# A change to a kernel

A Trainium2 kernel in Tile. Each change is traced through the code before it is run; then its result is given, and at the end why.

## The inputs

From the reference program:

~~~python
D_MODEL = 1024
BATCH = 1
SEQ = 256
DEPTH = 1
CHUNK = 64
N_META = 16
BLOCK = math.gcd(N_META, CHUNK)
N_MIXERS = 2
N_LAYERS_A = (DEPTH + N_MIXERS - 1) // N_MIXERS
N_LAYERS_B = DEPTH // N_MIXERS
EPS = 1e-6
D_FF = 2816
A_HEADS = 8
A_DK = D_MODEL // 2 // A_HEADS
A_DV = D_MODEL // A_HEADS
A_CONV = 4
A_QK = A_HEADS * A_DK
A_V = A_HEADS * A_DV
A_COLS = 2 * A_QK + 2 * A_V + 2 * A_HEADS
B_HEADS = 8
B_DK = 128
B_DV = D_MODEL // B_HEADS
B_F = B_HEADS * B_DK
B_I = B_HEADS * B_DV
B_COLS = 2 * B_F + 2 * B_I
DEPTH_2 = 2
N_A_LAYERS = DEPTH_2 // 2
N_B_LAYERS = DEPTH_2 - N_A_LAYERS
NEG_INF = -1e30
GDN_QK_HEADS = 8
GDN_V_HEADS = 16
GDN_HEAD_DIM = 128
GDN_QK_DIM = GDN_QK_HEADS * GDN_HEAD_DIM
GDN_V_DIM = GDN_V_HEADS * GDN_HEAD_DIM
GDN_CONV_DIM = 2 * GDN_QK_DIM + GDN_V_DIM
GDN_IN_DIM = GDN_CONV_DIM + GDN_V_DIM + 2 * GDN_V_HEADS
GDN_CONV_WIDTH = 4
GDN_CHUNK = 64
SWA_Q_HEADS = 16
SWA_KV_HEADS = 4
SWA_GROUP = SWA_Q_HEADS // SWA_KV_HEADS
SWA_WINDOW = 128
def setup_inputs(seed=0):
    out = dict(first_inputs(seed))
    for name, value in second_inputs(seed + 1).items():
        if name != "x":
            out[name + "_2"] = value
    return out
def setup_inputs(seed=0):
    import zlib
    import numpy as np
    out = dict(_drawn_inputs(seed))
    spreads = {}
    factors = {'a_conv_b': 3.451,
     'a_norm_w_2': 4.205,
     'a_out_norm_w_2': 6.774,
     'kv_norm_w_2': 8.0,
     'b_norm_w_2': 8.0,
     'b_sinks_2': 197.091,
     'ffn_norm_w_2': 4.184,
     'ffn_conv_b_2': 4.063,
     'final_norm_w_2': 22.533,
     'rel_bias_table_2': 3.201}
    for name, (base, spread) in spreads.items():
        noise = np.random.default_rng([zlib.crc32(name.encode()), seed]).standard_normal(out[name].shape)
        drawn = base * np.exp(spread * noise) if base else spread * noise
        out[name] = jnp.asarray(drawn.astype(out[name].dtype))
    for name, factor in factors.items():
        out[name] = (out[name] * factor).astype(out[name].dtype)
    return out
~~~

## The kernel

This version passes the check below. Parts that the changes do not touch are left out, as marked.

~~~python
import math
from contextlib import ExitStack, contextmanager
import numpy as np
import concourse.bass as bass
import concourse.tile as tile
from concourse import mybir
from concourse._compat import with_exitstack
F32 = mybir.dt.float32
F32R = mybir.dt.float32r
I32 = mybir.dt.int32
AF = mybir.ActivationFunctionType
ALU = mybir.AluOpType
AX = mybir.AxisListType
PSUM = bass.MemoryType.PSUM
DRAM = bass.MemoryType.DRAM
D = 1024
KD = 8
NM = 16
SEQ = 256
TT = NM + SEQ
KF = 22
EPS = 1e-6
NEG = -1e30
G_COL = 0
AC_W = 96
AC_B = AC_W + 32
GC_W = AC_B + 8
FC_W = GC_W + 128
FC_B = FC_W + 2 * 132
WO_C = FC_B + 88
NCOL = WO_C + 1
LOOK = 3
K_ID = 0
K_TRI = 128
K_ML = 256
K_GD = 512
K_LV = 640
NKC = K_LV + 64
class Weave:
    def __init__(self, pe):
        self.pe, self.now = pe, 0.0
        self.done, self.fillers, self.chains, self.active, self.delayed = set(), [], [], [], []
    def mark(self, *name):
        self.done.add(name)
    def later(self, gen, lat):
        self.delayed.append([self.now + lat, gen])
    def step(self):
        while self.fillers:
            try:
                r = next(self.fillers[0])
            except StopIteration:
                self.fillers.pop(0)
                return True
            if r is None:
                self.now += self.pe
                return True
            return False
        return False
    def advance(self, c, pool):
        try:
            cost, lat = next(c[1])
            self.now += cost
            c[0] = self.now + lat
        except StopIteration:
            pool.remove(c)
    def need(self, name):
        while name not in self.done:
            ready = [c for c in self.delayed if c[0] <= self.now]
            if ready:
                self.advance(ready[0], self.delayed)
            elif not self.step():
                self.now = min(c[0] for c in self.delayed)
    def run(self, conc):
        while self.chains or self.active or self.delayed or self.fillers:
            for c in list(self.chains):
                if len(self.active) < conc and all(d in self.done for d in c[0]):
                    self.active.append([self.now, c[1]])
                    self.chains.remove(c)
            pick = None
            for pool in (self.delayed, self.active):
                for c in pool:
                    if pick is None and c[0] <= self.now:
                        pick = (c, pool)
            if pick is not None:
                self.advance(*pick)
            elif not self.step():
                wait = [c[0] for c in self.delayed + self.active]
                self.now = min(wait) if wait else self.now
@with_exitstack
def stack_kernel(ctx, tc, w, xt, cols, rows, gw, baw, rel, kc, kb, out, dbg=None, stop=None):
    nc = tc.nc
    V, S, P_, T_ = nc.vector, nc.scalar, nc.gpsimd, nc.tensor
    const = ctx.enter_context(tc.tile_pool(name="const", bufs=1))
    wraw = ctx.enter_context(tc.tile_pool(name="wraw", bufs=4))
    wspl = ctx.enter_context(tc.tile_pool(name="wspl", bufs=5))
    act_p = ctx.enter_context(tc.tile_pool(name="act", bufs=1))
    wk = ctx.enter_context(tc.tile_pool(name="wk", bufs=2))
    sm = ctx.enter_context(tc.tile_pool(name="sm", bufs=2))
    pp = ctx.enter_context(tc.tile_pool(name="pp", bufs=1, space=PSUM))
    rot = [0]
    def ps_mm(tag=None):
        if tag is None:
            rot[0] += 1
            tag = "st" if rot[0] % 3 == 0 else "mm"
        return pp.tile([128, 512], F32, name=tag, tag=tag, bufs=2 if tag == "st" else 4)
    def ps_ax():
        return pp.tile([128, 512], F32, name="ax", tag="ax", bufs=2)
    state = {"next": 0, "half": {}, "extra": None, "end": 0}
    NH = 2 * w.shape[0]
    def in_extra(u):
        return state["extra"] is not None and u < state["end"] and u % 8 in (1, 4, 7)
    def load_half(u, raw=None):
        if raw is None:
            raw = wraw.tile([128, 1024], F32, name="raw", tag="raw")
            nc.sync.dma_start(out=raw, in_=w[u // 2, :, (u % 2) * 1024:(u % 2) * 1024 + 1024])
        pool = state["extra"] if in_extra(u) else wspl
        hi = pool.tile([128, 1024], F32R, name="whi", tag="whi")
        lo = pool.tile([128, 1024], F32R, name="wlo", tag="wlo")
        for c in ((0, 512), (512, 1024)):
            S.copy(hi[:, c[0]:c[1]], raw[:, c[0]:c[1]])
        for c in ((0, 512), (512, 1024)) if u == 0 else ((0, 1024),):
            V.tensor_tensor(out=lo[:, c[0]:c[1]], in0=raw[:, c[0]:c[1]], in1=hi[:, c[0]:c[1]].bitcast(F32),
                            op=ALU.subtract)
        state["half"][u] = (hi, lo, pool)
    @contextmanager
    def more_weights(first, tiles):
        with tc.tile_pool(name="wx", bufs=3) as pool:
            state["extra"], state["end"] = pool, (first + tiles) // 8
            yield
            state["extra"] = None
    def ahead(cur, want):
        while state["next"] < NH and state["next"] <= want:
            u = state["next"]
            extra = in_extra(u)
            live = [v for v in range(cur, u) if state["half"][v][2] is (state["extra"] if extra else wspl)]
            if u > cur and len(live) >= (3 if extra else 5):
                break
            load_half(u)
            state["next"] += 1
    def wtile(base, i):
        t = base + i
        hf = t // 8
        ahead(hf, hf + LOOK)
        hi, lo, _ = state["half"][hf]
        c = (t % 8) * 128
        return hi[:, c:c + 128], lo[:, c:c + 128]
    h = act_p.tile([128, KD, TT], F32, name="h")
    xh = act_p.tile([128, KD, TT], F32R, name="xh")
    xl = act_p.tile([128, KD, TT], F32R, name="xl")
    colt = const.tile([128, NCOL], F32, name="colt")
    kct = const.tile([128, NKC], F32, name="kct")
    rowt = const.tile([128, 64], F32, name="rowt")
    nc.sync.dma_start(out=h[:, 0:2, :], in_=xt[:, 0:2, :])
    nc.scalar.dma_start(out=colt[:, 0:96], in_=cols[:, 0:96])
    raw0 = wraw.tile([128, 1024], F32, name="raw", tag="raw")
# ... lines 156 to 164 left out
    ones = const.tile([128, 128], F32, name="ones")
    V.memset(ones, 1.0)
    epsc = const.tile([128, 2], F32, name="epsc")
    V.memset(epsc[:, 0:1], EPS)
    V.memset(epsc[:, 1:2], 4.0 * EPS)
    dm0 = const.tile([128, 1], F32, name="dm0")
    S.activation(out=dm0, in_=epsc[:, 0:1], func=AF.Silu)
    def after(first, then):
        tc.add_manual_dep(then.ins, first.ins.name,
                          mybir.DependencyInfo(mybir.DependencyClass.NoSync, mybir.DependencyReason.DATA),
                          reason="order")
    lastsilu = [None]
    background = []
    def gcol(i, k):
        return colt[:, G_COL + i * 8 + k:G_COL + i * 8 + k + 1]
    def mm3(ps, wt, x, first, last):
        hi, lo = wt
        xhh, xll = x
        T_.matmul(ps, hi, xhh, start=first, stop=False)
        T_.matmul(ps, hi, xll, start=False, stop=False)
        T_.matmul(ps, lo, xhh, start=False, stop=last)
    def proj_m(base, m, kt, rhs, T, tag=None):
        ps = ps_mm(tag)[:, :T]
        for k in range(kt):
            mm3(ps, wtile(base, m * kt + k), rhs(k), k == 0, k == kt - 1)
        return ps
    def proj(base, nm, kt, rhs, T, evac, group=0, mid=None):
        m = 0
        if group:
            pss = [ps_mm()[:, :T] for _ in range(group)]
            for k in range(kt):
                xhh, xll = rhs(k)
                wts = [wtile(base, k * group + j) for j in range(group)]
                for j in range(group):
                    T_.matmul(pss[j], wts[j][0], xhh, start=(k == 0), stop=False)
                for j in range(group):
                    T_.matmul(pss[j], wts[j][1], xhh, start=False, stop=False)
                for j in range(group):
                    T_.matmul(pss[j], wts[j][0], xll, start=False, stop=(k == kt - 1))
            if mid is not None:
                mid()
            for j in range(group):
                evac(j, pss[j])
            m = group
        for m in range(m, nm):
            evac(m, proj_m(base, m, kt, rhs, T))
    def rsqrt_dve(v, n, pool):
        y = pool.tile([128, n], F32, name="rq_y")
        t = pool.tile([128, n], F32, name="rq_t")
# ... lines 214 to 223 left out
    class Norm:
        def __init__(self, T, pe=False):
            self.T = T
            self.pe = [ps_ax(), ps_ax()] if pe else None
            self.acc = wk.tile([128, TT], F32, name="acc", tag="acc", bufs=2)
            self.n = 0
        def add(self, src, warm=True):
            a = self.acc[:, :self.T]
            if self.pe is not None:
                sq = wk.tile([128, TT], F32, name="sq", tag="sq", bufs=3)
                S.activation(out=sq[:, :self.T], in_=src, func=AF.Square)
                for i in range(2):
                    T_.matmul(self.pe[i][:, 0:1], sq[:, i * 128:i * 128 + 128], ones[:, 0:1],
                              start=self.n == 0, stop=self.n == KD - 1)
                a = sq
            elif self.n == 0:
                S.activation(out=a, in_=src, func=AF.Square)
            else:
                sq = wk.tile([128, TT], F32, name="sq", tag="sq", bufs=3)
                S.activation(out=sq[:, :self.T], in_=src, func=AF.Square)
                if self.n < KD - 1:
                    V.tensor_tensor(out=a, in0=a, in1=sq[:, :self.T], op=ALU.add)
                else:
                    self.last = sq
            self.n += 1
            if self.n == 4 and warm:
                d = sm.tile([128, 1], F32, name="dmy", tag="dmy")
                S.activation(out=d, in_=a[:, 0:1], func=AF.Sqrt)
        def finish(self, half=False, act=True):
            T = self.T
            offs = (0, NM, NM + 128) if T == TT else (0, 128)
            n = len(offs)
            c = 4.0 if half else 1.0
            sd = sm.tile([128, 3], F32, name="sd", tag="sd")
            if self.pe is not None:
                for i in range(n):
                    V.tensor_scalar(out=sd[:, i:i + 1], in0=self.pe[i][:, 0:1], scalar1=c / D, scalar2=c * EPS,
                                    op0=ALU.mult, op1=ALU.add)
            else:
                pa = ps_ax()
                for i, o in enumerate(offs):
# ... lines 265 to 272 left out
            if act:
                S.activation(out=sd[:, :n], in_=sd[:, :n], func=AF.Sqrt)
                rt = sm.tile([128, 3], F32, name="rt", tag="rt", bufs=3)
                V.reciprocal(rt[:, :n], sd[:, :n])
            else:
                rt = rsqrt_dve(sd[:, :n], n, sm)
            pb = ps_ax()
            for i, o in enumerate(offs):
                wd = NM if (T == TT and i == 0) else 128
                T_.matmul(pb[:, o:o + wd], rt[:, i:i + 1].to_broadcast([128, 128]), ident[:, :wd],
                          start=True, stop=True)
            rb = wk.tile([128, TT], F32, name="rb", tag="rb", bufs=2)
# ... lines 285 to 287 left out
    def prep(k, gi, t0):
        hk = h[:, k, t0:]
        S.activation(out=xh[:, k, t0:], in_=hk, func=AF.Identity, scale=gcol(gi, k))
        V.scalar_tensor_tensor(out=xl[:, k, t0:], in0=hk, scalar=gcol(gi, k),
                               in1=xh[:, k, t0:].bitcast(F32), op0=ALU.mult, op1=ALU.subtract)
    def prep_full(k, gi, t0, rb):
        hk = h[:, k, t0:]
        T = TT - t0
        xn = wk.tile([128, TT], F32, name="xn", tag="sq", bufs=3)
        V.scalar_tensor_tensor(out=xn[:, :T], in0=hk, scalar=gcol(gi, k), in1=rb[:, :T],
                               op0=ALU.mult, op1=ALU.mult)
        S.copy(xh[:, k, t0:], xn[:, :T])
        V.tensor_tensor(out=xl[:, k, t0:], in0=xn[:, :T], in1=xh[:, k, t0:].bitcast(F32), op=ALU.subtract)
    def rescale(gi, t0, rb):
        for k in range(KD):
            prep_full(k, gi, t0, rb)
    def xrhs(t0):
        return lambda k: (xh[:, k, t0:], xl[:, k, t0:])
    def split(dh, dl, src):
        S.copy(dh, src)
        V.tensor_tensor(out=dl, in0=src, in1=dh.bitcast(F32), op=ALU.subtract)
    def done(name):
        if dbg is not None and name in dbg:
            nc.sync.dma_start(out=dbg[name], in_=h)
        return stop == name
    def down(base, kt, rhs, T, t0, post, fin, group=0):
        if post is None:
            def evac(m, ps):
                V.tensor_tensor(out=h[:, m, t0:], in0=ps, in1=h[:, m, t0:], op=ALU.add)
                fin(m)
# ... lines 318 to 321 left out
        with tc.tile_pool(name="yg", bufs=1) as yp:
            yg = yp.tile([128, KD, TT], F32, name="yg")
            def evac(m, ps):
                nrm.add(ps)
                S.activation(out=yg[:, m, :T], in_=ps, func=AF.Identity, scale=gcol(gi, m))
            proj(base, KD, kt, rhs, T, evac, group)
            _, rb = nrm.finish(half)
            for m in range(KD):
                t = wk.tile([128, TT], F32, name="t1", tag="t1", bufs=2)
                V.tensor_tensor(out=t[:, :T], in0=yg[:, m, :T], in1=(nrm.pb if m < 2 else rb)[:, :T], op=ALU.mult)
                V.tensor_tensor(out=h[:, m, t0:], in0=h[:, m, t0:], in1=t[:, :T], op=ALU.add)
                fin(m)
    def ffn(base, T, t0, rb, conv, post, fin, group=4, gi=None):
        with tc.tile_pool(name="hid", bufs=1) as hp, more_weights(base, 66 * KD):
            hh = hp.tile([128, KF, T], F32R, name="hh")
            hl = hp.tile([128, KF, T], F32R, name="hl")
            pend = {}
            def evac(m, ps):
# ... lines 340 to 342 left out
                t = wk.tile([128, TT], F32, name="fu", tag=f"fu{m % 2}", bufs=3 - m % 2)[:, :T]
                if conv is None:
                    V.tensor_tensor(out=t, in0=ps, in1=rb[:, :T], op=ALU.mult)
                else:
                    c = j + KF * (m % 2)
                    wc = lambda tap: colt[:, FC_W + conv * 132 + tap * 44 + c:FC_W + conv * 132 + tap * 44 + c + 1]
                    if m < group:
                        zr = wk.tile([128, TT], F32, name="zr", tag="sq", bufs=3)[:, :T]
# ... lines 351 to 357 left out
                if m % 2 == 0:
                    S.activation(out=t, in_=t, func=AF.Silu)
                    pend[j] = t
                else:
                    s = pend.pop(j)
                    V.tensor_tensor(out=t, in0=s, in1=t, op=ALU.mult)
                    split(hh[:, j, :], hl[:, j, :], t)
            proj(base, 2 * KF, KD, xrhs(t0), T, evac, group=group, mid=None if gi is None else lambda: rescale(gi, t0, rb))
            down(base + 2 * KF * KD, KF, lambda k: (hh[:, k, :], hl[:, k, :]), T, t0, post, fin, 2)
    base = 0
# ... lines 368 to 382 left out
    def fin(m):
        prep(m, 2, 0)
        if m == KD - 1:
            for k in range(KD):
                n1.add(h[:, k, :])
    ffn(base, TT, 0, rb, None, (1, True), fin, group=0)
    base += 66 * KD
    _, rb = n1.finish()
    if done("ffn1"):
        return
    def lnsig(x, n, pool, dep=None):
        a = pool.tile([128, n], F32, name="lg_a")
        V.scalar_tensor_tensor(out=a, in0=x, scalar=-1.0, in1=x, op0=ALU.mult, op1=ALU.max)
        e = pool.tile([128, n], F32, name="lg_e")
        ins = S.activation(out=e, in_=a, func=AF.Exp, scale=-1.0)
        if dep is not None:
            after(dep, ins)
        V.tensor_scalar(out=a, in0=e, scalar1=2.0, scalar2=None, op0=ALU.add)
        V.reciprocal(a, a)
        y = pool.tile([128, n], F32, name="lg_y")
# ... lines 403 to 410 left out
    def fin(m):
        prep(m, 4, NM)
        if m == KD - 1:
            for k in range(KD):
                n2.add(h[:, k, NM:])
    with tc.tile_pool(name="ml", bufs=1) as mp, tc.tile_pool(name="mw", bufs=2) as mq, more_weights(base, 32 * KD):
        qk = mp.tile([128, 8, TT], F32, name="qk")
        va = mp.tile([128, 3, 8, 130], F32, name="va")
        hh = mp.tile([128, 8, SEQ], F32R, name="mhh")
        hl = mp.tile([128, 8, SEQ], F32R, name="mhl")
        P_.memset(va[:, :, :, 128:130], 1.0)
        gwt = mp.tile([128, KD, 16], F32, name="gwt")
        nc.gpsimd.dma_start(out=gwt, in_=gw)
        gwh = mp.tile([128, KD, 16], F32R, name="gwh")
        gwl = mp.tile([128, KD, 16], F32R, name="gwl")
        split(gwh, gwl, gwt)
        def ev_qk(m, ps):
            c = (4, 5, 6, 7, 0, 1, 2, 3)[m]
            zr = wk.tile([128, TT], F32, name="zr", tag="fu0", bufs=3)
            V.tensor_tensor(out=zr, in0=ps, in1=rb, op=ALU.mult)
            wc = lambda tap: colt[:, AC_W + tap * 8 + c:AC_W + tap * 8 + c + 1]
            y = wk.tile([128, TT], F32, name="cy", tag="fu1", bufs=2)
            S.activation(out=y, in_=zr, func=AF.Identity, scale=wc(3), bias=colt[:, AC_B + c:AC_B + c + 1])
            for d in (1, 2, 3):
                V.scalar_tensor_tensor(out=y[:, d:], in0=zr[:, :TT - d], scalar=wc(3 - d), in1=y[:, d:],
                                       op0=ALU.mult, op1=ALU.add)
            lastsilu[0] = S.activation(out=qk[:, c, :], in_=y, func=AF.Silu)
        def ev_v(m, ps):
            vr = wk.tile([128, TT], F32, name="vr", tag="fu0", bufs=3)
            V.tensor_tensor(out=vr, in0=ps, in1=rb, op=ALU.mult)
            pt = ps_ax()
            T_.transpose(pt[:, 0:128], vr[:, NM:NM + 128], ident)
            T_.transpose(pt[:, 128:256], vr[:, NM + 128:], ident)
            T_.transpose(pt[:16, 256:384], vr[:, 0:NM], ident)
            S.copy(va[:, 1:3, m, 0:128], pt[:, 0:256].rearrange("p (a b) -> p a b", a=2))
            S.copy(va[:16, 0, m, 0:128], pt[:16, 256:384])
        proj(base, 4, KD, xrhs(0), TT, ev_v, group=4)
        def vp(m):
            ev_v(m, proj_m(base, vpos[m], KD, xrhs(0), TT))
        def kqp(m):
            ev_qk(m, proj_m(base, kqpos[m], KD, xrhs(0), TT))
# ... lines 452 to 454 left out
        g_sb = mp.tile([128, 3, 16], F32, name="g_sb")
# ... lines 456 to 458 left out
        gr = mp.tile([16, TT], F32, name="gr")
# ... lines 460 to 467 left out
        fx = mp.tile([128, 24], F32, name="fx")
        V.tensor_copy(fx.rearrange("p (a b) -> p a b", a=3), g_sb[:, :, 8:16])
        lg = lnsig(fx, 24, mp)
        lf = mp.tile([128, 3, 8], F32, name="lf")
# ... lines 472 to 483 left out
        F_ = mp.tile([128, 2, 8], F32, name="F_")
        V.tensor_copy(F_, psf[:, 8:24].rearrange("p (a b) -> p a b", a=2))
        G_ = mp.tile([128, 3, 8], F32, name="G_")
# ... lines 487 to 496 left out
        gt = mp.tile([8, TT], F32, name="gt")
        V.tensor_copy(gt, pst[:8, :TT])
        mt = mp.tile([8, TT], F32, name="mt")
# ... lines 500 to 505 left out
        M_ = mp.tile([128, 2, 8], F32, name="M_")
        V.tensor_copy(M_, psm[:, 0:16].rearrange("p (a b) -> p a b", a=2))
        wms, wxs, pns, ogs = {}, {}, {}, {}
        def exp_after(ins):
            after(lastsilu[0], ins)
        def sc(hd):
# ... lines 512 to 519 left out
            wx = mq.tile([128, 384], F32, name="wx", tag="wx", bufs=3)
# ... lines 521 to 525 left out
            wm = mq.tile([16, 256], F32, name="wm", tag="wm", bufs=3)
# ... lines 527 to 533 left out
        def num(hd):
# ... lines 535 to 542 left out
            dn = sm.tile([128, 2], F32, name="dn", tag="dn")
# ... lines 544 to 547 left out
            hb = mq.tile([128, 2, 128], F32, name="hb", tag="hb")
# ... lines 549 to 551 left out
        def fin_head(hd):
            hb = pns.pop(hd)
            pt = ps_ax()
            for i in range(2):
                T_.transpose(pt[:, i * 128:i * 128 + 128], hb[:, i, :], ident)
            y = mq.tile([128, 256], F32, name="my", tag="my")
            V.scalar_tensor_tensor(out=y, in0=ogs.pop(hd), scalar=1.0, in1=pt[:, 0:256], op0=ALU.add, op1=ALU.mult)
            split(hh[:, hd, :], hl[:, hd, :], y)
        def ogp(m):
            ps = proj_m(base, ogpos[m], KD, xrhs(NM), SEQ)
            t = wk.tile([128, TT], F32, name="ot", tag="fu0", bufs=3)
            V.tensor_tensor(out=t[:, :SEQ], in0=ps, in1=rb[:, NM:], op=ALU.mult)
            og = mq.tile([128, SEQ], F32, name="og", tag="og", bufs=6)
            S.activation(out=og, in_=t[:, :SEQ], func=AF.Tanh, scale=0.5)
            ogs[m] = og
# ... lines 567 to 569 left out
        em = mp.tile([128, 2, 8], F32, name="em")
        V.tensor_tensor(out=em, in0=F_, in1=M_, op=ALU.add)
        exp_after(S.activation(out=em, in_=em, func=AF.Exp, scale=-1.0))
# ... lines 573 to 578 left out
                ogp(4 + i // 2)
            if i + 2 < 8:
                sc(i + 2)
            if i:
                fin_head(i - 1)
        fin_head(7)
        base += 24 * KD
        down(base, 8, lambda k: (hh[:, k, :], hl[:, k, :]), SEQ, NM, (3, False), fin, group=4)
        base += 8 * KD
    if done("ml"):
        return
    _, rb = n2.finish()
    gdr = ctx.enter_context(tc.tile_pool(name="gdr", bufs=1, space=DRAM))
    ud = [gdr.tile([128, 16, 128], F32, name=f"ud{i}") for i in range(2)]
    xyd = [gdr.tile([128, 16, 256], F32, name=f"xyd{i}") for i in range(2)]
    def zero(i, j):
        nc.gpsimd.dma_start(out=xyd[i][:, 2 * j:2 * j + 2, :].rearrange("p a (b c) -> p (a b) c", c=128),
                            in_=ml_mask[:, 128:256].unsqueeze(1).to_broadcast([128, 4, 128]))
    background[:] = [lambda i=i, j=j: zero(i, j) for i in range(2) for j in range(8)]
    n3 = []
    def fin(m):
        prep(m, 6, NM)
        if m == 0:
            n3.append(Norm(SEQ, True))
        n3[0].add(h[:, m, NM:])
    ffn(base, SEQ, NM, rb, None, (5, True), fin)
    base += 66 * KD
    if done("ffn2"):
        return
    _, rb = n3[0].finish()
    n4 = Norm(SEQ)
    with tc.tile_pool(name="gd", bufs=1) as gp, tc.tile_pool(name="gw", bufs=2) as gq:
        def unit():
            return gp.tile([128, SEQ], F32, name="u1k", tag="u1k", bufs=58)
        def unit_r():
            return gp.tile([128, SEQ], F32R, name="u1k", tag="u1k", bufs=58)
        Vn = gp.tile([128, 2, 16, 128], F32, name="Vn")
        bat = unit()
        nc.gpsimd.dma_start(out=bat, in_=baw.rearrange("p a b -> p (a b)"))
        bah, bal = unit_r(), unit_r()
        split(bah, bal, bat)
        bah = bah.rearrange("p (a b) -> p a b", a=KD)
        bal = bal.rearrange("p (a b) -> p a b", a=KD)
        r16 = [gp.tile([128, 4, 128], F32, name=f"R16_{i}") for i in range(2)]
        for r in r16:
            P_.memset(r, 0.0)
        pss = ps_mm("mm")
        qT, kT = {}, {}
        def conv4(c, ps, scaled=True):
            if not scaled:
                zr = wk.tile([128, TT], F32, name="zr", tag="sq", bufs=3)[:, :SEQ]
                V.tensor_tensor(out=zr, in0=ps, in1=rb[:, :SEQ], op=ALU.mult)
                ps = zr
            wc = lambda tap: colt[:, GC_W + tap * 32 + c:GC_W + tap * 32 + c + 1]
            y = wk.tile([128, TT], F32, name="gy", tag="fu0", bufs=3)[:, :SEQ]
            S.activation(out=y, in_=ps, func=AF.Copy, scale=wc(3))
            for d in (1, 2, 3):
                V.scalar_tensor_tensor(out=y[:, d:], in0=ps[:, :SEQ - d], scalar=wc(3 - d), in1=y[:, d:],
                                       op0=ALU.mult, op1=ALU.add)
            return y
        fill = Weave(pe=0.32)
        def ev_qk(m, ps):
            y = conv4((m + 8) % 16, ps, m >= 4)
            dst = unit()
            (kT if m < 8 else qT)[m % 8] = dst
            lastsilu[0] = S.activation(out=dst, in_=y, func=AF.Silu)
            sq = wk.tile([128, TT], F32, name="sq", tag="sq", bufs=3)
            S.activation(out=sq[:, :SEQ], in_=dst, func=AF.Square)
            fill.later(sumsq(m, sq), 4.5)
        def sumsq(m, sq):
            for i in range(2):
                T_.matmul(pss[:, i * 16 + m:i * 16 + m + 1], sq[:, i * 128:i * 128 + 128], ones[:, 0:1],
                          start=True, stop=True)
            fill.mark("q", m)
            yield 0.43, 0.0
        def qkp(m):
            ps = ps_mm()[:, :SEQ]
            for k in range(KD):
                mm3(ps, wtile(base, m * KD + k), xrhs(NM)(k), k == 0, k == KD - 1)
                yield
            ev_qk(m, ps)
        def vp(m):
            ps = ps_mm(None if m < 8 else "st")[:, :SEQ]
            b0 = base + (128 + m * KD if m < 8 else 192 + (2 + m) * KD)
            for k in range(KD):
                mm3(ps, wtile(b0, k), xrhs(NM)(k), k == 0, k == KD - 1)
                yield
            y = conv4(16 + m, ps)
            if m < 8:
                lastsilu[0] = S.activation(out=y, in_=y, func=AF.Silu)
            else:
                t = wk.tile([128, TT], F32, name="vs", tag="fu1", bufs=2)[:, :SEQ]
                S.activation(out=t, in_=y, func=AF.Tanh, scale=0.5)
                V.scalar_tensor_tensor(out=y, in0=t, scalar=1.0, in1=y, op0=ALU.add, op1=ALU.mult)
            if m == 7:
                fill.mark("v7")
            fill.later(vt(m, y), 4.5)
        def vt(m, y):
            pt = ps_ax()
            for i in range(2):
                T_.transpose(pt[:, i * 128:i * 128 + 128], y[:, i * 128:i * 128 + 128], ident)
            for i in range(2):
                S.activation(out=Vn[:, i, m, :], in_=pt[:, i * 128:i * 128 + 128], func=AF.Copy,
                             scale=(nk if m < 8 else nkh)[:, i, m // 2:m // 2 + 1])
            fill.mark("v", m)
            yield 0.43, 0.0
        bar = gp.tile([32, SEQ], F32, name="bar")
        bab = gp.tile([128, 2, 32], F32, name="bab")
        def gates():
            psb = ps_ax()
            for k in range(KD):
                mm3(psb[:32, :SEQ], (bah[:, k, :], bal[:, k, :]), xrhs(NM)(k), k == 0, k == KD - 1)
            S.copy(bar, psb[:32, :SEQ])
            yield 2.6, 2.0
            pbt = ps_ax()
            for i in range(2):
                T_.transpose(pbt[:, i * 32:i * 32 + 32], bar[:, i * 128:i * 128 + 128], ident[:32, :32])
            V.tensor_copy(bab, pbt[:, 0:64].rearrange("p (a b) -> p a b", a=2))
            yield 0.2, 0.0
            fill.mark("b")
        ssk = gp.tile([128, 2, 8], F32, name="ssk")
        nq2 = gp.tile([128, 2, 8], F32, name="nq2")
        nk = gp.tile([128, 2, 8], F32, name="nk")
        nkh = gp.tile([128, 2, 8], F32, name="nkh")
        rk2 = gp.tile([128, 2, 8], F32, name="rk2")
        ax_ = gp.tile([128, 2, 16], F32, name="ax_")
        ea = gp.tile([128, 16], F32, name="ea")
        gg = gp.tile([128, 2, 16], F32, name="gg")
        bt = gp.tile([128, 2, 16], F32, name="bt")
        cc = gp.tile([128, 2, 16], F32, name="cc")
        cn = gp.tile([128, 2, 16], F32, name="cn")
        gc = gp.tile([128, 2, 16], F32, name="gc")
        gx = gp.tile([128, 16], F32, name="gx")
        def ex(*args, **kw):
            after(lastsilu[0], S.activation(*args, **kw))
        def norms():
            psv = pss[:, 0:32].rearrange("p (a b) -> p a b", a=2)
            V.tensor_scalar(out=ssk, in0=psv[:, :, 0:8], scalar1=EPS, scalar2=None, op0=ALU.add)
            V.tensor_scalar(out=nq2, in0=psv[:, :, 8:16], scalar1=EPS, scalar2=4.0 * 128.0 * EPS,
                            op0=ALU.add, op1=ALU.mult)
            sskf = ssk.rearrange("p a b -> p (a b)")
            rk = rsqrt_dve(sskf, 16, gp)
            V.tensor_tensor(out=nk.rearrange("p a b -> p (a b)"), in0=sskf, in1=rk, op=ALU.mult)
            V.tensor_scalar(out=nkh, in0=nk, scalar1=0.5, scalar2=None, op0=ALU.mult)
            V.reciprocal(rk2.rearrange("p a b -> p (a b)"), sskf)
            fill.mark("n")
            yield 0.0, 0.0
        def gates2():
            V.tensor_tensor(out=ax_, in0=bab[:, :, 16:32],
                            in1=rowt[:, 16:32].unsqueeze(1).to_broadcast([128, 2, 16]), op=ALU.add)
            axf = ax_.rearrange("p a b -> p (a b)")
            lg = lnsig(axf, 32, gp, lastsilu[0])
            V.tensor_scalar(out=axf, in0=axf, scalar1=0.0, scalar2=None, op0=ALU.max)
            V.scalar_tensor_tensor(out=axf, in0=lg, scalar=2.0, in1=axf, op0=ALU.mult, op1=ALU.add)
            ex(out=ea, in_=rowt[:, 32:48], func=AF.Exp)
            V.scalar_tensor_tensor(out=gg, in0=ax_, scalar=-1.0, in1=ea.unsqueeze(1).to_broadcast([128, 2, 16]),
                                   op0=ALU.mult, op1=ALU.mult)
            ex(out=bt, in_=bab[:, :, 0:16], func=AF.Exp, scale=-1.0)
            btf = bt.rearrange("p a b -> p (a b)")
            V.tensor_scalar(out=btf, in0=btf, scalar1=1.0, scalar2=None, op0=ALU.add)
            V.reciprocal(btf, btf)
            for i in range(2):
                V.tensor_tensor(out=cc[:, i, :].rearrange("p (a b) -> p a b", b=2),
                                in0=bt[:, i, :].rearrange("p (a b) -> p a b", b=2),
                                in1=rk2[:, i, :].unsqueeze(2).to_broadcast([128, 8, 2]), op=ALU.mult)
            V.tensor_scalar(out=cn, in0=cc, scalar1=-1.0, scalar2=None, op0=ALU.mult)
            yield 0.0, 4.0
            pgc = ps_ax()
            for i in range(2):
                T_.matmul(pgc[:, i * 16:i * 16 + 16], tri, gg[:, i, :], start=True, stop=True)
            T_.matmul(pgc[:, 32:48], ones, gg[:, 0, :], start=True, stop=True)
            V.tensor_copy(gc, pgc[:, 0:32].rearrange("p (a b) -> p a b", a=2))
            V.tensor_tensor(out=gx, in0=pgc[:, 32:48], in1=gc[:, 0, :], op=ALU.subtract)
            yield 0.3, 1.0
            fill.mark("g")
        N21, A, zs, hhs, hls = {}, {}, {}, {}, {}
        def diag(t, n):
            return [bass.AP(tensor=t.tensor, offset=t.offset + (256 * 8 * n + n) * a,
                            ap=[[8 * n, 16], [128 * n, 16], [1, n]]) for a in range(8)]
        def zp(m):
            ps = ps_mm("st")[:, :SEQ]
            b0 = base + 192 + (m if m < 10 else m + 8) * KD
            for k in range(KD):
                mm3(ps, wtile(b0, k), xrhs(NM)(k), k == 0, k == KD - 1)
                yield
            t = wk.tile([128, TT], F32, name="zt", tag="fu1", bufs=2)[:, :SEQ]
            S.activation(out=t, in_=ps, func=AF.Tanh, scale=0.5)
            z = unit()
            V.scalar_tensor_tensor(out=z, in0=t, scalar=1.0, in1=ps, op0=ALU.add, op1=ALU.mult)
            zs[m] = z
            fill.mark("z", m)
        def stage1(q8):
            kt, qt = kT.pop(q8), qT.pop(q8)
            pk = ps_mm("mm")
            T_.matmul(pk[:, 0:256], kt[:, 0:128], kt, start=True, stop=True)
            T_.matmul(pk[:, 256:384], kt[:, 128:256], kt[:, 128:256], start=True, stop=True)
            pq = ps_mm("mm")
            T_.matmul(pq[:, 0:256], kt[:, 0:128], qt, start=True, stop=True)
            T_.matmul(pq[:, 256:384], kt[:, 128:256], qt[:, 128:256], start=True, stop=True)
            U, A[q8], N21[q8] = [unit(), unit()], [unit(), unit(), unit()], unit()
            for j in range(2):
                vh = 2 * q8 + j
                pg = ps_ax()
                for i in range(2):
                    T_.matmul(pg[:, i * 128:i * 128 + 128], gc[:, i, vh:vh + 1].to_broadcast([128, 128]), ident,
                              start=True, stop=True)
                dc = gq.tile([128, 384], F32, name="dc", tag="dc", bufs=2)
                for i in range(2):
                    V.scalar_tensor_tensor(out=dc[:, i * 256:i * 256 + 128], in0=pg[:, i * 128:i * 128 + 128],
                                           scalar=gc[:, i, vh:vh + 1], in1=gd_mask, op0=ALU.subtract, op1=ALU.min)
                ex(out=dc[:, 128:256], in_=pg[:, 128:256], func=AF.Exp, bias=gx[:, vh:vh + 1])
                dv = dc.rearrange("p (a b) -> p a b", a=3)[:, 0:3:2, :]
                ex(out=dv, in_=dv, func=AF.Exp)
                for i in range(2):
                    V.scalar_tensor_tensor(out=U[j][:, i * 128:i * 128 + 128], in0=pk[:, i * 256:i * 256 + 128],
                                           scalar=cn[:, i, vh:vh + 1], in1=dc[:, i * 256:i * 256 + 128],
                                           op0=ALU.mult, op1=ALU.mult)
                c0 = 4 * (q8 % 4) + 2 * j
                nc.sync.dma_start(out=ud[q8 // 4][:, c0:c0 + 2, :], in_=U[j])
                V.tensor_tensor(out=N21[q8][:, j * 128:j * 128 + 128], in0=pk[:, 128:256], in1=dc[:, 128:256],
                                op=ALU.mult)
                V.tensor_tensor(out=A[q8][j], in0=pq[:, 0:256], in1=dc[:, 0:256], op=ALU.mult)
                V.tensor_tensor(out=A[q8][2][:, j * 128:j * 128 + 128], in0=pq[:, 256:384], in1=dc[:, 256:384],
                                op=ALU.mult)
                yield 1.06, 1.5
        def front(hf):
            for q8 in range(4 * hf, 4 * hf + 4):
                yield from stage1(q8)
            fill.mark("s", hf)
        def invert(hf):
            B = gp.tile([128, 16, 16], F32, name="B", tag="B", bufs=1)
            for a, src in enumerate(diag(ud[hf], 16)):
                (nc.gpsimd if a % 2 else nc.sync).dma_start(out=B[16 * a:16 * a + 16], in_=src)
            Z = gp.tile([128, 16, 16, 2], F32, name="Zs", tag="Zs", bufs=1)
            X, Y = Z[:, :, :, 0], Z[:, :, :, 1]
            P_.memset(Z, 0.0)
            P_.memset(Z.rearrange("p a b t -> p (a b t)")[:, 0:512:34], 1.0)
            yield 0.0, 9.0
            for i in range(1, 16):
                t = gp.tile([128, 15, 15], F32, name="tmp", tag="tmp", bufs=1)
                V.tensor_tensor(out=t[:, 0:i, 0:i], in0=X[:, 0:i, 0:i].rearrange("p k j -> p j k"),
                                in1=B[:, 0:i, i].unsqueeze(1).to_broadcast([128, i, i]), op=ALU.mult)
                V.reduce_sum(out=X[:, i, 0:i], in_=t[:, 0:i, 0:i], axis=AX.X)
                yield 0.0, 0.6
            S.copy(Y, X.rearrange("p i j -> p j i"))
            for a, dst in enumerate(diag(xyd[hf], 32)):
                (nc.gpsimd if a % 2 else nc.sync).dma_start(out=dst, in_=Z[16 * a:16 * a + 16].rearrange("p a b t -> p a (b t)"))
            yield 0.0, 6.0
            fill.mark("i", hf)
        def levels(q8):
            u = [unit(), unit()]
# ... lines 830 to 832 left out
            XY = gq.tile([128, 4, 256], F32, name="XY", tag="XY", bufs=2)
# ... lines 834 to 837 left out
            X, Y = xyv[:, :, :, 0], xyv[:, :, :, 1]
            yield 0.0, 3.0
            R = r16[q8 % 2]
            def us(g, r0, nr, c0, ncl):
                return u[g // 2][r0:r0 + nr, (g % 2) * 128 + c0:(g % 2) * 128 + c0 + ncl]
            Rh = R.rearrange("p g (b h n) -> p g b h n", h=2, n=16)
            def pv(t):
                return t.rearrange("p (g b n) -> p g b n", g=4, n=16)
# ... lines 846 to 861 left out
            r32 = gq.tile([128, 4, 32], F32, name="r32", tag="r32", bufs=2)
# ... lines 863 to 883 left out
            r64 = gq.tile([128, 4, 64], F32, name="r64", tag="r64", bufs=2)
# ... lines 885 to 895 left out
        def solve(q8, Y):
            n21 = N21.pop(q8)
            pc = gq.tile([128, 4, 128], F32, name="pc", tag="pc", bufs=2)
            fill.need(("v", 2 * q8))
            fill.need(("v", 2 * q8 + 1))
            pw = ps_mm("mm")
            for j in range(2):
# ... lines 903 to 911 left out
            V.tensor_tensor(out=Vn[:, 1, 2 * q8:2 * q8 + 2, :], in0=Vn[:, 1, 2 * q8:2 * q8 + 2, :],
                            in1=pw2[:, 0:256].rearrange("p (a b) -> p a b", a=2), op=ALU.subtract)
            yield 0.43, 1.0
            pw3 = ps_mm("mm")
            for j in range(2):
                vh = 2 * q8 + j
                T_.matmul(pw3[:, j * 128:j * 128 + 128], Y[:, 2 * j + 1], Vn[:, 1, vh, :], start=True, stop=True)
                S.activation(out=pc[:, 2 * j + 1, :], in_=pw3[:, j * 128:j * 128 + 128], func=AF.Copy,
                             scale=cc[:, 1, vh:vh + 1])
            yield 0.43, 1.0
            yield from outp(q8, pc)
        def outp(q8, pc):
            aa = A.pop(q8)
            po = ps_mm("mm")
            ss = sm.tile([128, 4], F32, name="ss", tag="ss")
            for j in range(2):
                o0 = j * 256
                T_.matmul(po[:, o0:o0 + 128], aa[j][:, 0:128], pc[:, 2 * j, :], start=True, stop=True)
                T_.matmul(po[:, o0 + 128:o0 + 256], aa[j][:, 128:256], pc[:, 2 * j, :], start=True, stop=False)
                T_.matmul(po[:, o0 + 128:o0 + 256], aa[2][:, j * 128:j * 128 + 128], pc[:, 2 * j + 1, :],
                          start=False, stop=True)
            obs = [unit(), unit()]
            ob = [obs[g // 2][:, (g % 2) * 128:(g % 2) * 128 + 128] for g in range(4)]
            for g in range(4):
                S.activation(out=ob[g], in_=po[:, g * 128:g * 128 + 128], func=AF.Square,
                             accum_out=ss[:, g:g + 1])
            rv = sm.tile([128, 4], F32, name="rv", tag="rv")
            V.scalar_tensor_tensor(out=rv.rearrange("p (j i) -> p j i", j=2),
                                   in0=ss.rearrange("p (j i) -> p j i", j=2), scalar=4.0 / 128.0,
                                   in1=nq2[:, :, q8].unsqueeze(1).to_broadcast([128, 2, 2]),
                                   op0=ALU.mult, op1=ALU.add)
            ro = rsqrt_dve(rv, 4, sm)
            for g in range(4):
                S.activation(out=ob[g], in_=po[:, g * 128:g * 128 + 128], func=AF.Copy, scale=ro[:, g:g + 1])
            yield 1.28, 4.5
            pt = ps_mm("mm")
            for g in range(4):
                T_.transpose(pt[:, g * 128:g * 128 + 128], ob[g], ident)
            for j in range(2):
                vh = 2 * q8 + j
                fill.need(("z", vh))
                y = gq.tile([128, 256], F32, name="gyo", tag="gyo", bufs=1)
                V.scalar_tensor_tensor(out=y, in0=pt[:, j * 256:j * 256 + 256], scalar=colt[:, WO_C:WO_C + 1],
                                       in1=zs.pop(vh), op0=ALU.mult, op1=ALU.mult)
                hhs[vh], hls[vh] = unit_r(), unit_r()
                split(hhs[vh], hls[vh], y)
            yield 0.85, 1.5
            fill.mark("h", q8)
        base_o = base + 48 * KD
        def op_first():
            pss = [ps_mm("st")[:, :SEQ], ps_mm("st")[:, :SEQ], ps_ax()[:, :SEQ], ps_ax()[:, :SEQ]]
            for k in range(16):
                while ("h", k // 2) not in fill.done:
                    yield ("h", k // 2)
                for j in range(4):
                    mm3(pss[j], wtile(base_o, 4 * k + j), (hhs[k], hls[k]), k == 0, k == 15)
                    yield
            for j in range(4):
                ev_o(j, pss[j])
        def ev_o(m, ps):
            V.tensor_tensor(out=h[:, m, NM:], in0=ps, in1=h[:, m, NM:], op=ALU.add)
            prep(m, 9, NM)
            n4.add(h[:, m, NM:])
        proj(base, 4, KD, xrhs(NM), SEQ, ev_qk, group=4, mid=lambda: rescale(6, NM, rb))
        fill.fillers = [qkp(m) for m in range(4, 16)] + [vp(m) for m in range(8)] + [zp(m) for m in range(10)]
        fill.fillers += [vp(m) for m in range(8, 16)] + [zp(m) for m in range(10, 16)] + [op_first()]
        fill.chains = [([], gates()), ([("q", m) for m in range(16)], norms()), ([("v7",), ("b",)], gates2()),
                       ([("g",)], front(0)), ([("s", 0)], invert(0)), ([("s", 0)], front(1)),
                       ([("s", 1), ("i", 0)], invert(1))]
        fill.chains += [([("i", q8 // 4)] + ([("h", q8 - 2)] if q8 > 1 else []), levels(q8)) for q8 in range(8)]
        fill.run(4)
        for m in range(4, KD):
            ev_o(m, proj_m(base_o, m, 16, lambda k: (hhs[k], hls[k]), SEQ))
        base += 64 * KD
    if done("gdn"):
        return
    _, rb = n4.finish()
    n5 = Norm(SEQ)
    def fin(m):
        prep(m, 7, NM)
        n5.add(h[:, m, NM:])
    bctx = ctx.enter_context(ExitStack())
    bp = bctx.enter_context(tc.tile_pool(name="bias", bufs=1))
    relt = bp.tile([32, 16], F32, name="relt")
    kbt = bp.tile([33, 384], F32, name="kbt")
    msk = bp.tile([16, 384], F32, name="msk")
    bv = bp.tile([16, 384], F32, name="bv")
    Tb = bp.tile([128, 16, 256], F32, name="Tb")
    bvd = gdr.tile([16, 16, 384], F32, name="bvd")
    def bias_in():
        nc.gpsimd.dma_start(out=relt, in_=rel)
        nc.gpsimd.dma_start(out=kbt, in_=kb)
        nc.gpsimd.dma_start(out=msk, in_=bass.AP(tensor=kb.tensor, offset=kb.offset + 32 * 384, ap=[[0, 16], [1, 384]]))
    def bias_rows():
        pb = ps_ax()
        T_.matmul(pb[:16, 0:384], relt, kbt[:32, :], start=True, stop=True)
        V.tensor_tensor(out=bv, in0=pb[:16, 0:384], in1=msk, op=ALU.add)
        nc.gpsimd.dma_start(out=bvd.rearrange("q h x -> h q x"), in_=bv.unsqueeze(1).to_broadcast([16, 16, 384]))
    def bias_tile(a):
        nc.gpsimd.dma_start(out=Tb[16 * a:16 * a + 16], in_=bass.AP(
            tensor=bvd.tensor, offset=bvd.offset + 127 - 16 * a, ap=[[16 * 384 - 1, 16], [384, 16], [1, 256]]))
    background[:] = [bias_in, lambda: None, bias_rows, lambda: None] + [lambda a=a: bias_tile(a) for a in range(8)]
    ffn(base, SEQ, NM, rb, 0, None, fin, gi=9)
    base += 66 * KD
    if done("ffn3"):
        return
    rt, rb = n5.finish()
    n6 = Norm(SEQ)
    def fin(m):
        prep(m, 10, NM)
        n6.add(h[:, m, NM:])
    with more_weights(base, 20 * KD), tc.tile_pool(name="at", bufs=1) as ap_, tc.tile_pool(name="aw", bufs=2) as aq:
        kk = ap_.tile([128, 2, SEQ], F32, name="kk")
        vt = ap_.tile([128, 2, 256], F32, name="vt")
        hh = ap_.tile([128, 8, SEQ], F32R, name="ahh")
        hl = ap_.tile([128, 8, SEQ], F32R, name="ahl")
        def ev_kv(m, ps):
            if m < 2:
                V.tensor_tensor(out=kk[:, m, :], in0=ps, in1=rb[:, :SEQ], op=ALU.mult)
            else:
                t = wk.tile([128, TT], F32, name="vtt", tag="fu0", bufs=3)[:, :SEQ]
                S.copy(t, ps)
                pt = ps_ax()
                for i in range(2):
                    T_.transpose(pt[:, i * 128:i * 128 + 128], t[:, i * 128:i * 128 + 128], ident)
                for i in range(2):
                    S.activation(out=vt[:, i, (m - 2) * 128:(m - 2) * 128 + 128], in_=pt[:, i * 128:i * 128 + 128],
                                 func=AF.Copy, scale=rt[:, i:i + 1])
        proj(base, 4, KD, xrhs(NM), SEQ, ev_kv, group=4)
        base += 4 * KD
        for k in range(KD):
            prep(k, 8, NM)
        qts, pts = {}, {}
        def qp(m):
            ps = proj_m(base, m, KD, xrhs(NM), SEQ)
            qt = aq.tile([128, SEQ], F32, name="qt", tag="qt", bufs=2)
            V.tensor_tensor(out=qt, in0=ps, in1=rb[:, :SEQ], op=ALU.mult)
            qts[m] = qt
        def hq_of(m, hf):
            return (m if m < 4 else m + 4) + 4 * hf
        def sco(m):
            qt = qts.pop(m)
            h0 = hq_of(m, 0)
            mx = sm.tile([128, 2, 2], F32, name="mx", tag="mx")
            ss = []
            for hf in range(2):
# ... lines 1058 to 1064 left out
                s = aq.tile([128, 384], F32, name="s", tag="s", bufs=4)
# ... lines 1066 to 1072 left out
            nm = sm.tile([128, 2, 2], F32, name="nm", tag="nm")
            dn = sm.tile([128, 2, 2], F32, name="adn", tag="adn", bufs=3)
            es = sm.tile([128, 2, 2], F32, name="es", tag="es")
# ... lines 1076 to 1089 left out
        def pv(m):
            ss, dn = pts.pop(m)
            pTs = []
            for hf in range(2):
# ... lines 1094 to 1096 left out
                pT = aq.tile([128, 384], F32, name="pT", tag="pT", bufs=3)
# ... lines 1098 to 1109 left out
            on = aq.tile([128, 256], F32, name="on", tag="on", bufs=2)
# ... lines 1111 to 1131 left out
    bctx.close()
    if done("attn"):
        return
    _, rb = n6.finish()
    n7 = Norm(SEQ)
    ffn(base, SEQ, NM, rb, 1, None, lambda m: n7.add(h[:, m, NM:]), gi=10)
    base += 66 * KD
    if done("ffn4"):
        return
    _, rb = n7.finish()
    for k in range(KD):
        o = wk.tile([128, TT], F32, name="o", tag="sq", bufs=3)[:, :SEQ]
# ... lines 1144 to 1146 left out
def _tiles(wm, order, group=0):
    k, m = wm.shape
    t = wm.reshape(k // 128, 128, m // 128, 128).transpose(2, 0, 1, 3)[order]
    return np.concatenate([t[:group].transpose(1, 0, 2, 3).reshape(-1, 128, 128), t[group:].reshape(-1, 128, 128)])
def _buckets():
    n = np.arange(128)
    nf = np.maximum(n, 1).astype(np.float32)
    large = 16 + (np.log(nf / np.float32(16)) / np.float32(math.log(8.0)) * np.float32(16)).astype(np.int32)
    return np.where(n < 16, n, np.minimum(large, 31))
# ... lines 1156 to 1213 left out
def kernel(**inputs):
# ... lines 1215 to 1219 left out
    for n, a in arrs.items():
        arrays[f"in_{n}"] = a
        args[n] = nc.dram_tensor(f"in_{n}", a.shape, mybir.dt.from_np(a.dtype), kind="ExternalInput").ap()
    out = nc.dram_tensor("out_t", (128, 8, SEQ), F32, kind="ExternalOutput").ap()
# ... lines 1224 to 1230 left out
~~~

## The check

Each version is built for the chip and then run in the instruction-level simulator with its race detector on. The run must end, and the outputs must be finite and agree with the reference within bounds. A version can fail by a data race, a semaphore race, a deadlock, NaN or inf, wrong values, a read of memory that it has not written, or a refusal by the build. The simulator fills memory that was never written with NaN and refuses most reads of bytes that still belong to an earlier tile. Tile gives a tile its slot at its first write; tiles of one tag take their slots in the order in which the code first writes them, while other ready work may be reordered; a deadlock over slots is found when the kernel is built. The race detector takes semaphore waits and drains, with what follows from them, as order. Queue order serves between TensorE's matmuls and transposes, except in the row-tile case below; on another engine it does not order a compute instruction's write after an earlier compute instruction's read, whatever the distance. It also counts as data races, when nothing orders them, two engines on one PSUM bank and 32-partition quadrant, reads included; two matmuls from different row tiles of one tiling mode into one bank and quadrant; and two Pool instructions in which different Q7 cores both read or both write the same 16 partitions, the cores being counted from each operand's start partition. A wait on an engine's compute instruction covers its earlier compute instructions. Most reads of SBUF or PSUM bytes last written under another tensor's name are refused, padding included.

## Change 1, to the kernel above

~~~diff
--- before.py
+++ after.py
@@ -642,10 +642,11 @@
             dst = unit()
             (kT if m < 8 else qT)[m % 8] = dst
             lastsilu[0] = S.activation(out=dst, in_=y, func=AF.Silu)
+            fill.later(sumsq(m, dst), 4.0 + (6.0 + 2.0 * m if m < 4 else 2.0))
+        def sumsq(m, src):
             sq = wk.tile([128, TT], F32, name="sq", tag="sq", bufs=3)
-            S.activation(out=sq[:, :SEQ], in_=dst, func=AF.Square)
-            fill.later(sumsq(m, sq), 4.5)
-        def sumsq(m, sq):
+            S.activation(out=sq[:, :SEQ], in_=src, func=AF.Square)
+            yield 0.0, 2.0
             for i in range(2):
                 T_.matmul(pss[:, i * 16 + m:i * 16 + m + 1], sq[:, i * 128:i * 128 + 128], ones[:, 0:1],
                           start=True, stop=True)
@@ -674,6 +675,8 @@
                 fill.mark("v7")
             fill.later(vt(m, y), 4.5)
         def vt(m, y):
+            while ("n",) not in fill.done:
+                yield 0.0, 0.5
             pt = ps_ax()
             for i in range(2):
                 T_.transpose(pt[:, i * 128:i * 128 + 128], y[:, i * 128:i * 128 + 128], ident)
@@ -742,14 +745,14 @@
                                 in0=bt[:, i, :].rearrange("p (a b) -> p a b", b=2),
                                 in1=rk2[:, i, :].unsqueeze(2).to_broadcast([128, 8, 2]), op=ALU.mult)
             V.tensor_scalar(out=cn, in0=cc, scalar1=-1.0, scalar2=None, op0=ALU.mult)
-            yield 0.0, 4.0
+            yield 0.0, 7.0
             pgc = ps_ax()
             for i in range(2):
                 T_.matmul(pgc[:, i * 16:i * 16 + 16], tri, gg[:, i, :], start=True, stop=True)
             T_.matmul(pgc[:, 32:48], ones, gg[:, 0, :], start=True, stop=True)
             V.tensor_copy(gc, pgc[:, 0:32].rearrange("p (a b) -> p a b", a=2))
             V.tensor_tensor(out=gx, in0=pgc[:, 32:48], in1=gc[:, 0, :], op=ALU.subtract)
-            yield 0.3, 1.0
+            yield 0.3, 2.5
             fill.mark("g")
         N21, A, zs, hhs, hls = {}, {}, {}, {}, {}
         def diag(t, n):
@@ -975,7 +978,7 @@
         proj(base, 4, KD, xrhs(NM), SEQ, ev_qk, group=4, mid=lambda: rescale(6, NM, rb))
         fill.fillers = [qkp(m) for m in range(4, 16)] + [vp(m) for m in range(8)] + [zp(m) for m in range(10)]
         fill.fillers += [vp(m) for m in range(8, 16)] + [zp(m) for m in range(10, 16)] + [op_first()]
-        fill.chains = [([], gates()), ([("q", m) for m in range(16)], norms()), ([("v7",), ("b",)], gates2()),
+        fill.chains = [([("q", 4)], gates()), ([("q", m) for m in range(16)], norms()), ([("v7",), ("b",)], gates2()),
                        ([("g",)], front(0)), ([("s", 0)], invert(0)), ([("s", 0)], front(1)),
                        ([("s", 1), ("i", 0)], invert(1))]
         fill.chains += [([("i", q8 // 4)] + ([("h", q8 - 2)] if q8 > 1 else []), levels(q8)) for q8 in range(8)]
~~~

### Trace

1. The hunks in order.
- Hunk 1: the `Square` and the `sq` tile (pool `wk`, tag `sq`, 3 slots) move from `ev_qk` into the delayed generator `sumsq`, which now reads `dst` (tag `u1k`). The delay becomes 10, 12, 14, 16 for m = 0..3 and 6 otherwise. A `yield 0.0, 2.0` precedes the matmuls into `pss`.
- Hunk 2: `vt` yields until `("n",)` is marked; this touches `y` (tag `fu0`, 3 slots), `ax` and `Vn`.
- Hunk 3: two latencies in `gates2`, 4.0 to 7.0 and 1.0 to 2.5.
- Hunk 4: `gates()` now depends on `("q", 4)`; this touches `ax`, `bar` and `bab`.

2. The clock of `Weave`. Each filler `yield` adds 0.32, so one projection takes 8 × 0.32 = 2.56, and its evacuation runs on the ninth `next` at no cost. `proj(..., ev_qk, group=4)` calls `ev_qk(0..3)` at `now` = 0. `qkp(4)` evacuates at 2.56 and `qkp(m)` at 2.56(m−3) plus the costs of other generators. Those costs are 0.43 for each finished `sumsq` and 2.6 + 0.2 for `gates`.

3. The `sumsq` timeline.
- `sumsq(4)` is due at 8.56: the Square is traced near 8.6, the matmuls and the mark near 10.6.
- `sumsq(0)` squares near 10 and finishes near 12; `sumsq(5)` is due at 11.1; `sumsq(1)` at 12; `sumsq(6)` at 13.7; `sumsq(2)` at 14; `sumsq(3)` at 16.
- `gates` becomes active near 11 and moves the clock by 2.6 to about 13.7.
- `run` scans `self.delayed` in list order, which is 0, 1, 2, 3, 5, 6, 7.

4. Do more than three `sq` tiles wait for readers, with a reader stuck behind a blocked writer? At about 13.7, tile 0 and possibly tile 5 are written and not yet read, and the ready entries are 0 (second stage), 1 (first stage), 5 and 6. List order traces:
- the matmuls of 0, clock 14.1;
- removal of 0 in the next pass, since `yield 0.43, 0.0` makes it ready at once;
- Square 1, then Square 2 (due 14);
- entry 5, then Square 6.

If `gates` was picked just before 11.12, entry 5 has not yet squared. The mark of 4 cannot come before 8.56 + 2 = 10.56, and its cost brings the clock to at least 10.99. On the 0.32 grid, Square 4 is traced at 8.64 and becomes ready at 10.64. The step times are 10.24, 10.56, 10.88, so the matmuls are traced at 10.88 and the clock reaches 11.31. Entry 5 (due 11.12) then squares at 11.31, before `gates`, because `delayed` is scanned first. `gates` moves the clock to 13.91.

5. Continuing from 13.91.
- Live tiles are 0 (squared at 10.24) and 5. The matmuls of 0 are traced, clock 14.34, which leaves {5}.
- Square 1 and Square 2 give {5, 1, 2}, three slots. List order reaches 5 (ready at 13.31) before 6, so its matmuls are traced, clock 14.77, leaving {1, 2}.
- Square 6 (due 13.68) gives {1, 2, 6}. Entry 7 was evacuated at 10.24 and is due at 16.24; entry 3 is due at 16.
- Fillers step from 14.77: 15.09, 15.41, 15.73. `gates` is due at 15.91, so at 16.05 entry 3 is ready first. Entries 1 and 2 are ready only at 16.34.
- Square 3 is therefore traced as a fourth tile while 1, 2 and 6 are unread in trace order.

6. Is that a deadlock? Square 3 needs a slot that the matmuls of `sumsq(1)` free. Those matmuls need only Square 1, which is earlier, and the `pss` bank, which has held its slot since the first write at 10.88. They take no new slot, and ready work may be reordered, so TensorE can issue them while Square 3 waits. ScalarE can likewise do its other ready work. The cycle is not closed. The tile that waits gets its slot after one pair of matmuls.

7. `pss` flags. Each matmul writes one column with `start=True, stop=True`. The Trainium skill, page "PSUM — Partial Sum Buffer", states that `first_mm` clears the written-bits of the bank but not its data. Nothing accumulates here, so the new order 4, 0, 5, ... leaves all 32 columns intact. `norms` waits for all sixteen `("q", m)` marks, each set after its matmuls.

8. The slot of `pss`. It has tag `mm` with 4 slots and is first written at 10.88. The four group tiles were read by `ev_qk` before `fill.run`. Afterwards `pss` holds one slot until `norms`, and projections rotate through three `mm` slots and two `st` slots, each freed by `conv4`. `conv4` needs `fu0` slots, which the `Silu` frees in this phase.

9. Does `dst` still hold the Silu output when it is squared? `sumsq` receives the tile itself. Its only writer is the Silu traced in `ev_qk`. `kT.pop` in `stage1` follows `("g",)`, far later. The number of `unit()` tiles is unchanged. The `zr` tiles of tag `sq` for m < 4 are written and read inside `conv4`, before any Square.

10. Hunk 2: how long does `vt(0)` hold `fu0`? Call T the evacuation time of `qkp(15)`.
- `sumsq(15)` squares at T + 6 and marks near T + 8.3; `norms` starts on the next loop, so `("n",)` is set near T + 9.
- `vp(0)` evacuates near T + 2.6 + 0.43, `vp(1)` near T + 6, and `vp(2)` near T + 9, counting the costs of `sumsq(13)`, `sumsq(14)` and `sumsq(15)`.
- `vt(0)` is due near T + 7.5, before the mark, so it spins. Each spin sets `c[0] = now + 0.5`, so fillers still step and the Python loop ends.
- `vt(0)` resumes near T + 9.5; `vp(3)`, the fourth `fu0` tile, evacuates near T + 12. At most three are unread.

The new wait is what keeps the reads of `nk` and `nkh` after their writes in `norms`. `norms` finds an active place, since `gates` has long finished and `conc` is 4.

11. Hunk 4. `("q", 4)` is marked as a two-element tuple, which matches the dependency. `gates` reads `xh` and `xl` after `rescale`, which `mid` traced inside `proj`. Its two `ax` tiles are each evacuated in the same stage, and `("b",)` is marked long before `("v7",)`.

12. Hunk 3 and the later chains. `front(0)` starts about 4.5 later, so roughly two more filler projections precede `stage1`. Could the `u1k` count exceed 58?
- Units before `front`: 16 for q and k, with `bat` released after its `split`, and `bah` and `bal` released after `gates`.
- `zp` adds at most 16, and each `stage1` takes 6 and frees 2, with `U` freed after its DMA.
- The `z` tiles 0..9 were traced before `levels` already. The shift brings later `z` tiles and the `vp(8..15)` outputs slightly earlier relative to the chains; `vt` writes `Vn`, not units.
- After both fronts the count is at most 8 × 4 + 16 = 48, plus the units of `levels`, `outp` and `hhs`/`hls`, which replace popped `A`, `N21` and `z` tiles.
- Lines of `levels` and `solve` are left out, so the peak cannot be formed exactly.

`gc`, `gx` and `cn` are written before `fill.mark("g")`. `rk2` comes from `norms`, traced before `("v7",)`.

13. Weighing. No operand, engine or shape is new, and Tile draws every dependency from trace order. The riskiest new access is the read of `nk` in `vt(0)`, which the later `sumsq(15)` would place before its writer; `while ("n",) not in fill.done` closes it. The remaining risk is a slot deadlock: the fourth `sq` tile in step 5, or the `u1k` peak in step 12. Neither was followed to a cycle. The version is expected to pass.

Verdict before the run: it passes the check (chance of passing: 77 in 100).

### Result

The version passed the check.

## Why change 1 passed

A near version read memory that it had not written, or went out of bounds:

~~~text
RuntimeError: Attempt to read data for sbuf tensor nk_6802 (id: 830) accessed memory that's potentially conflicting with
  - wlo_3871 (line 118, id: 478)
~~~

From that version to this one:

~~~diff
--- before.py
+++ after.py
@@ -676,4 +676,6 @@
             fill.later(vt(m, y), 4.5)
         def vt(m, y):
+            while ("n",) not in fill.done:
+                yield 0.0, 0.5
             pt = ps_ax()
             for i in range(2):
~~~

The exposed access is the `scale=(nk if m < 8 else nkh)[...]` read in `vt`. Only `norms` writes `nk`, and `norms` waits for all sixteen `("q", m)` marks. The deciding rule comes from the code: `Weave` fixes the trace order, and Tile orders a read behind a write only if the write was traced first.

In the kernel before the change only the clock protected this read. With T the evacuation of `qkp(15)`, `sumsq(15)` was due at T + 4.5 and `vt(0)` no earlier than T + 7.06. After the change, a hand count gives T = 39.11, `vt(0)` due at 46.60, the mark `("q", 15)` at 47.65 and `norms` at 48.08. The loop `while ("n",) not in fill.done` holds `vt(0)` back until 48.72.

The near version lacks exactly that loop, and its run refused a read of `nk_6802` over bytes of `wlo_3871`. The message names no instruction. The reader is likely the `Copy` in `vt(0)`, traced at 46.69 before any write of `nk`, so the bytes still belonged to an earlier weight tile. `vt(1)`, due at 49.59, comes after `norms`. On a chip that read would scale `Vn` for head 0 by stale bytes (not run).

The trace in hindsight. Step 10 decided it, placing `vt(0)` near T + 7.5, before `("n",)` near T + 9; the recount gives T + 7.49 and T + 8.97. Step 3 is false in one time: it has `sumsq(0)` finish near 12, but `gates` moves the clock from 11.31 to 13.91 first, and the matmuls of `sumsq(0)` are traced at 13.91, as step 5 then has it.

Step 5 stopped one tile short: after `gates` moves the clock to 16.25, Square 7 is traced as a fifth `sq` tile while 1, 2, 6 and 3 are unread. Step 6's argument covers it, and the build found no slot deadlock. Step 12 rested on left-out lines of `levels` and `solve` and could not form the `u1k` peak; the pass settles that 58 slots gave no deadlock.

To carry over. When delays change in a trace-time scheduler such as `Weave`, list each tile read by a delayed generator, and check that a mark rather than the clock puts its writer earlier in trace order.
